# A change to a kernel

A Trainium2 kernel in raw Bass. Each change is traced through the code before it is run; then its result is given, and at the end why.

## The inputs

From the reference program:

~~~python
D_MODEL = 1024
BATCH = 1
SEQ = 256
DEPTH = 2
CHUNK = 64
D_PLE = 256
N_EVEN = (DEPTH + 1) // 2
N_ODD = DEPTH // 2
D_FF = 2816
A_HEADS = 8
A_KV_HEADS = 2
A_GROUP = A_HEADS // A_KV_HEADS
A_HEAD_DIM = 64
A_WIDTH = A_HEADS * A_HEAD_DIM
A_KV_WIDTH = A_KV_HEADS * A_HEAD_DIM
A_WINDOW = 128
A_PREV_CHUNKS = A_WINDOW // CHUNK
B_WIDTH = 512
B_BLOCKS = 8
B_BLOCK = B_WIDTH // B_BLOCKS
B_CONV = 4
RG_C = 8.0
AB_PROJ = A_WIDTH + 2 * A_KV_WIDTH + 2 * B_WIDTH
C_HEADS = 8
C_HEAD_DIM = 128
C_WIDTH = C_HEADS * C_HEAD_DIM
C_CONV = 4
C_PROJ = 4 * C_WIDTH + 2 * C_HEADS
DN_ALPHA = (2.0 * DEPTH) ** 0.25
DN_BETA = (8.0 * DEPTH) ** -0.25
LN_EPS = 1e-5
NORM_EPS = 1e-6
NEG = -1e30
GRID_W = 64
CTX_LEN = 256
HEAD_DIM = 64
A_GROUP_2 = A_HEADS // A_KV_HEADS
B_HEADS = 8
NA_ROWS = 8
NA_COLS = 16
Q_BLOCK = 128
ROPE_THETA = 10000.0
MLA_HEADS = 16
MLA_Q_LORA = 768
MLA_KV_LORA = 256
MLA_NOPE_DIM = 64
MLA_ROPE_DIM = 32
MLA_V_DIM = 64
CONV_WIDTH = 3
N_MOD = 6
EPS = 1e-6
def setup_inputs(seed=0):
    out = dict(first_inputs(seed))
    for name, value in second_inputs(seed + 1).items():
        if name != "x":
            out[name + "_2"] = value
    return out
def setup_inputs(seed=0):
    import zlib
    import numpy as np
    out = dict(_drawn_inputs(seed))
    spreads = {}
    factors = {'ple_bg': 8.0,
     'a_sinks': 8.0,
     'b_conv_b': 5.25,
     'b_ba': 8.0,
     'b_bx': 8.0,
     'c_norm_g': 8.0,
     'ctx_2': 5.83,
     'l0_q_gain_2': 8.0,
     'l0_k_gain_2': 8.0,
     'l0_rpb_2': 27.446,
     'l0_ln1_b_2': 2.795,
     'l0_conv_b_2': 8.0,
     'l0_ln2_b_2': 2.795,
     'l1_cq_gain_2': 8.0,
     'l1_ckv_gain_2': 8.0,
     'l1_w_uq_2': 5.629,
     'l1_ln1_b_2': 2.929,
     'l1_conv_b_2': 36.611,
     'l1_ln2_b_2': 2.867}
    for name, (base, spread) in spreads.items():
        noise = np.random.default_rng([zlib.crc32(name.encode()), seed]).standard_normal(out[name].shape)
        drawn = base * np.exp(spread * noise) if base else spread * noise
        out[name] = jnp.asarray(drawn.astype(out[name].dtype))
    for name, factor in factors.items():
        out[name] = (out[name] * factor).astype(out[name].dtype)
    return out
~~~

## The kernel

This version passes the check below. Parts that the changes do not touch are left out, as marked.

~~~python
from contextlib import ExitStack
import numpy as np
import concourse.bass as bass
from concourse import mybir
F32 = mybir.dt.float32
F32R = mybir.dt.float32r
ACT = mybir.ActivationFunctionType
ALU = mybir.AluOpType
AX = mybir.AxisListType
P = 128
D = 1024
KC = D // P
T = 256
F = 2816
NT = F // P
NPAIR = NT // 2
CH = 64
SLOT = 2048
# ... lines 19 to 22 left out
MLA_H, NOPE, ROPE = 16, 64, 32
CQ, CKV = 768, 256
# ... lines 25 to 62 left out
RING = 5
# ... lines 64 to 84 left out
TILES = []
# ... lines 86 to 88 left out
BUF = []
PREV = []
def _plan():
# ... lines 92 to 161 left out
    first, last, both = TILE0["c_k"], TILE0["c_out"] + 8, TILE0["l0"]
# ... lines 163 to 168 left out
        elif name in ("ab_in", "ple_g_0"):
# ... lines 170 to 181 left out
LNS = ["ab", "c", "l0_1x", "l0_1c", "l0_2x", "l0_2c", "l1_1", "l1_2"]
# ... lines 183 to 185 left out
LN_LATE = LNS[2:]
# ... lines 187 to 194 left out
LN_TO_PARTS = ["ffn1_0", "ab", "ffn2_0", "ffn1_1", "c", "ffn2_1", "l1_1"]
LN_GB = {name: (f"ln_g{k // 3}{k % 3}", f"ln_b{k // 3}{k % 3}") for k, name in enumerate(LN_TO_PARTS[0:6])}
LN_COLS = ["l0_1", "l0_2", "l1_1"]
# ... lines 198 to 208 stand in the diff
    def __init__(self, sem, names):
        self.sem, self.names, self.done = sem, list(names), 0
    def __call__(self, name):
# ... lines 212 to 218 left out
def build_program(nc, wstream, params, consts, xin, cin, pin, wab, crow, out):
    with ExitStack() as top:
# ... lines 221 to 223 left out
        def put(name, shape, dtype=F32, over=None):
            size = 4 * int(np.prod(shape))
            if over is None:
                at = place[0]
                place[0] += -(-size // 32) * 32
                assert place[0] <= nc.sbuf_usable_end, (name, place[0], nc.sbuf_usable_end)
            else:
                base, off = over
                at, room = spots[base]
                assert off + size <= room, (name, off, size, room)
                at += off
            spots[name] = (at, size)
            return nc.alloc_sbuf_tensor_at(name, [P] + list(shape), dtype, offset=at)
        spots = {}
        ring = put("ring", [RING, SLOT])
        XH = put("XH", [8192])
        X, H = put("X", [2, KC, T], over=("XH", 0)), put("H", [2, KC, T], over=("XH", 16384))
        xc = put("xc", [2, KC, 2, T], F32R, ("XH", 0))
        xc_whole = put("xc_whole", [2, KC, 2, T], over=("XH", 0))
        Z = put("Z", [2, KC, T])
        big = put("big", [17408])
# ... lines 245 to 252 left out
        PV = put("PV", [N_PCOL])
        CN = put("CN", [N_CCOL])
        MOD = put("MOD", [2, 48, 2])
# ... lines 256 to 266 left out
        free = put("free", [3296])
        ada_out = put("ada_out", [D], over=("free", 0))
        ps = top.enter_context(nc.psum_tensor("ps", [P, 8, 512], F32))
        def const(name):
            return CN[:, CCOL[name]:CCOL[name] + dict(CONSTS)[name]]
# ... lines 272 to 276 left out
        row = lambda b: ps[:, b, 0:T]
# ... lines 278 to 284 left out
        proj_done, raw_done = sem("proj_tile_done"), sem("raw_tile_done")
        gate_up_done, down_done = sem("gate_up_done"), sem("down_done")
        ada_done, in_cond = sem("ada_slot_done"), [sem("in_cond_x"), sem("in_cond_ctx")]
        x_high, x_low = sem("x_high_done"), sem("x_low_done")
# ... lines 289 to 295 left out
        ln_done, rstd_done, z_normed, eps_set = (sem(n) for n in ("ln_done", "rstd_done", "z_normed", "eps_set"))
# ... lines 297 to 299 left out
        ln_cols_made, h_made, low_whole = sem("ln_columns_made"), sem("h_made"), sem("low_whole")
# ... lines 301 to 328 left out
        def tile_of(i):
            n, down, half = TILES[i]
# ... lines 331 to 333 left out
        def parts_of(i):
            hi, lo = (fwh, fwl) if TILE0["l0"] <= i < TILE0["l1"] else (wh, wl)
# ... lines 336 to 342 left out
        def dve_low(i):
            hi, lo = parts_of(i)
# ... lines 345 to 353 left out
        def dve_low_half(i, h):
            hi, lo = parts_of(i)
# ... lines 356 to 362 left out
        def dve_xlow(name, src):
            k = 4 * XSPLITS.index(name)
            for q in range(4):
                c = slice(2 * q, 2 * q + 2)
                dve.wait_ge(x_high, k + q + 1)
                dve.tensor_tensor(xs[:, c, 1, :], src[:, c, :], xs[:, c, 0, :].bitcast(F32),
                                  ALU.subtract).then_inc(x_low, 1)
        def x_split(name):
            return x_low, 4 * (XSPLITS.index(name) + 1)
        def pe_tile(i, b, parts=None, x=xs):
            w = BUF[i]
            pe.wait_ge(low_part, i + 1)
            for c in range(KC):
                if parts is not None and c % 2 == 0:
                    pe.wait_ge(x_low, parts + c // 2 + 1)
# ... lines 378 to 381 left out
        def pe_wait_high(parts, c, normed=None):
            if normed is not None and c % 2 == 0:
                pe.wait_ge(x_even, 4 * LN_TO_PARTS.index(normed) + c // 2 + 1)
            elif c % 2 == (normed is not None):
                pe.wait_ge(x_high, parts + c // 2 + 1)
        def pe_three_tiles(i, banks, parts, x=xs, normed=None, third=None):
# ... lines 388 to 405 left out
            for c in range(KC):
                if c % 2 == 0:
                    pe.wait_ge(x_low, parts + c // 2 + 1)
# ... lines 409 to 412 left out
        def x_parts(name):
            return 4 * XSPLITS.index(name)
        def tile_done(i):
            name, value = TAKEN[i]
            return signal[name], value
# ... lines 418 to 448 left out
        def dve_plus_bias(layer, blocks, conds, ones_at):
# ... lines 450 to 452 left out
            bias = PV[:, b + blocks.start:b + blocks.stop].unsqueeze(2).broadcast_to([P, n, conds.stop])
# ... lines 454 to 460 left out
        def ln_half(name):
            return LN_HALF.get(name, 0)
        def ln_banks(name):
            return LN_BANKS.get(name, (4, 5))
        def ln_scratch(name):
            if LNS.index(name) < 2:
                return H[:, 1, 0:4, :], H[:, 0, :, :]
            return ln_sum[:, :, :], ln_sq[:, :, :]
        def ln_cols(name, c):
            n, j = LN_COLS.index(name[0:4]), ln_half(name)
            return (ln_col[:, n, k, c, j:j + 1] for k in range(2))
# ... lines 472 to 481 stand in the diff
                return (z_paired_pool, 2 * POOLED.index(name) + q + 1) if q < 2 else (z_paired, PAIR0[name] + q - 1)
            return z_paired, PAIR0[name] + q + 1
# ... lines 484 to 487 left out
        def pe_mean(name):
            for q in range(4):
                pe.wait_ge(*paired(name, q))
                mm = pe.matmul(row(ln_banks(name)[0]), mean, ln_scratch(name)[0][:, q, :], start=(q == 0), stop=(q == 3))
            mm.then_inc(mean_done, 1)
# ... lines 493 to 537 left out
        def dve_centre(name, q):
            if q == 0:
                dve.wait_ge(mean_done, LNS.index(name) + 1)
            z = z_pair(name, q)
            dve.tensor_tensor(z, z, spread(row(ln_banks(name)[0])), ALU.subtract).then_inc(centred, 1)
        def dve_square_pair(name, q):
            sq = ln_scratch(name)[1]
            dve.wait_ge(squared, 4 * LNS.index(name) + q + 1)
            dve.tensor_tensor(sq[:, 2 * q, :], sq[:, 2 * q, :], sq[:, 2 * q + 1, :], ALU.add
                              ).then_inc(squares_paired if name in CENTRED else two_squares, 1)
        def dve_scaled(name, q):
            if q == 0:
                dve.wait_ge(rstd_done, LNS.index(name) + 1)
            if name in MOMENTS:
                dve.wait_ge(less_mean, 4 * MOMENTS.index(name) + q + 1)
            z = z_pair(name, q)
            dve.tensor_tensor(z, z, spread(rstd[:, 0:T]), ALU.mult).then_inc(z_normed, 1)
        def dve_less_mean(name, q):
# ... lines 556 to 561 left out
            dve.tensor_tensor(z, z, spread(row(ln_banks(name)[0])), ALU.subtract).then_inc(less_mean, 1)
# ... lines 563 to 570 left out
        def dve_low_of_gained(name, q):
            dve.wait_ge(x_high, x_parts(X_AFTER[name]) + q + 1)
            dve.wait_ge(z_gained, 8 * LNS.index(name) + 2 * q + 2)
            for c in (2 * q, 2 * q + 1):
                low = dve.scalar_tensor_tensor(xs[:, c, 1, :], Z[:, 0, c, :], pcol(LN_GB[name][1], c),
# ... lines 576 to 582 stand in the diff
                dve.tensor_scalar(x_whole(name, c), Z[:, ln_half(name), c, :], g, b, ALU.mult,
                                  ALU.add).then_inc(low_whole, 1)
# ... lines 585 to 590 stand in the diff
            for t in ahead[0:1]:
                dve_low(t)
            for q in range(4):
                dve_centre(name, q)
            for q in range(4):
                dve_square_pair(name, q)
            for t in ahead[1:2]:
                dve_low(t)
            dve_scaled(name, 0)
            dve_scaled(name, 1)
            if name in X_AFTER:
                dve_modulated_low(name, 0)
            dve_scaled(name, 2)
            if name in X_AFTER:
                dve_modulated_low(name, 1)
            dve_scaled(name, 3)
            if name in X_AFTER:
                dve_modulated_low(name, 2)
                dve_modulated_low(name, 3)
        def dve_moments(name):
# ... lines 611 to 614 left out
            dve.tensor_tensor(lnv[:, 0:T], row(ln_banks(name)[1]), rstd[:, 0:T], ALU.subtract).then_inc(var_ready, 1)
# ... lines 616 to 635 left out
        def act_square(name, q):
            if name in CENTRED:
                act.wait_ge(centred, 4 * CENTRED.index(name) + q + 1)
            else:
                act.wait_ge(z_done, Z0[name] + 2 * q + 2)
            act.activation(ln_scratch(name)[1][:, 2 * q:2 * q + 2, :], z_pair(name, q), ACT.Square).then_inc(squared, 1)
        def act_factor(name):
            i, eps = LNS.index(name), int(LNS.index(name) >= 2)
            if name in CENTRED:
                act.wait_ge(var_done, i + 1)
                act.activation(lnv[:, 0:T], row(ln_banks(name)[1]), ACT.Ln, bias=ln_eps[:, eps:eps + 1]).then_inc(ln_done, 1)
            else:
                act.wait_ge(var_ready, MOMENTS.index(name) + 1)
                act.activation(lnv[:, 0:T], lnv[:, 0:T], ACT.Ln, bias=ln_eps[:, eps:eps + 1]).then_inc(ln_done, 1)
            act.wait_ge(ln_done, i + 1)
            act.activation(rstd[:, 0:T], lnv[:, 0:T], ACT.Exp, scale=-0.5).then_inc(rstd_done, 1)
        def act_x_high(name, c):
# ... lines 653 to 655 left out
            else:
                g, b = ln_cols(name, c)
                act.wait_ge(z_normed, 4 * LN_LATE.index(name) + c // 2 + 1)
                h = act.activation(x_target(name, 0, c), Z[:, ln_half(name), c, :], ACT.Identity, scale=g, bias=b)
            if c % 2:
                h.then_inc(x_high, 1)
# ... lines 662 to 689 left out
        def act_token_norm(name):
            n = TOKEN_LNS.index(name)
            act.preload_act_table_set("natural_log_exp_and_others")
            for j in range(2):
# ... lines 694 to 698 left out
                for of in (slice(0, 2 * T),) if j == 0 else (slice(0, T), slice(T, 2 * T)):
                    act.activation(tok_z[:, j, of], ps[:, 2 * j, of], ACT.Identity, scale=tok_rs[:, j, :],
                                   bias=tok_nmr[:, j, :]).then_inc(tok_low_half, 1)
            for c in range(KC):
                if c % 2 == 0:
                    act.wait_ge(tok_turned, 4 * n + c // 2 + 1)
                h = act.activation(xs[:, c, 0, :], turned(c), ACT.Identity, scale=pcol(LN_GB[name][0], c),
                                   bias=pcol(LN_GB[name][1], c))
# ... lines 707 to 758 left out
        def act_residual(name, c0=0, c1=KC):
            n, j = LN_COLS.index(name[0:4]), ln_half(name)
            if name in X_AFTER:
                act.wait_ge(*x_split(X_AFTER[name]))
                act.wait_ge(x_high, x_parts(X_AFTER[name]) + 4)
            else:
                act.wait_ge(h_made, KC)
            for c in range(c0, c1):
                z = act.activation(Z[:, j, c, :], Z[:, j, c, :], ACT.Identity, scale=ln_res[:, n, 0, c:c + 1],
                                   bias=ln_res[:, n, 1, c:c + 1])
            if c1 == KC:
                z.then_inc(z_scaled, 1)
# ... lines 771 to 1001 left out
        def pe_raw_tiles(section, first, n_tiles, kc, rhs, N, bank, per_slot=2, M=P):
            for t in range(n_tiles):
                n = AT[section, first + t // per_slot]
                if t % per_slot == 0:
                    pe.wait_ge(*loaded(n))
                w = slot(n)[:, 0:kc * per_slot * M].rearrange("p (c m) -> p c m", c=kc)
                at, b = (t % per_slot) * M, bank(t)
                for c in range(kc):
                    mm = pe.matmul(ps[0:M, b, 0:N], w[:, c, at:at + M], rhs(c), start=(c == 0), stop=(c == kc - 1))
                mm.then_inc(raw_done, 1)
# ... lines 1012 to 1191 left out
            pe_three_tiles(t0, BANK_ORDER[0:3], x_parts("ab"), normed="ffn1_0")
# ... lines 1193 to 1289 left out
            for i in tiles("ffn2_0", 4):
# ... lines 1291 to 1371 left out
            for i in tiles("ffn2_0", 4):
# ... lines 1373 to 1381 left out
        def dve_add_branch(section, name, t, coef, half=0):
# ... lines 1383 to 1519 left out
        E, M, Tm, L64 = L, P0, PT1, LT
        S = [None, put("c_S1", [8, P], over=("big", 40960)), put("c_S2", [8, P], over=("big", 45056)),
             put("c_S3", [8, P], over=("hsc", 0))]
# ... lines 1523 to 1547 left out
        both = lambda *names: [(n, g) for n in names for g in G2]
# ... lines 1549 to 1569 left out
            def tile(t):
                if t == 31:
                    pe.wait_ge(*c_o_a.at("ln0"))
                elif t >= 26:
                    pe.wait_ge(c_z_a, t - 25)
                elif t >= 4:
                    pe.wait_ge(c_conv, t - 3 if t < 12 else t - 1)
                pe_tile(t0 + t, C_BANK[t])
# ... lines 1578 to 1982 left out
            for i in tiles("ffn2_1", 4):
# ... lines 1984 to 2220 left out
                    dve_low(tiles("ffn2_1", 4)[0])
                elif t == 5:
                    dve_low(tiles("ffn2_1", 4)[1])
                    dve_low(tiles("ffn2_1", 4)[2])
                elif t == 6:
                    dve_low(tiles("ffn2_1", 4)[3])
# ... lines 2227 to 2239 left out
        E_SLOTS = [("l0_in", j) for j in range(9)] + [("l0_out", j) for j in range(4)]
# ... lines 2241 to 2270 left out
        def pe_slot_tile(s, half, b, hi, lo, ready=None, before=0, N=2 * T):
# ... lines 2272 to 2512 left out
        f_high, f_low, f_bank, f_down20 = sem("f_high"), sem("f_low"), sem("f_bank_done"), sem("f_down20_done")
# ... lines 2514 to 2517 left out
        last_tile = lambda m: B0 + m if m else B0 - 1
        def pe_both_ffn():
# ... lines 2520 to 2543 left out
            def last_down(j, k):
                i = last_tile(NPAIR * j + k)
                hi, lo = last_parts(NPAIR * j + k)
# ... lines 2547 to 2563 left out
            for c in range(KC):
                if c % 2 == 0:
                    pe.wait_ge(x_low, x_parts("l0_c") + c // 2 + 1)
# ... lines 2567 to 2587 left out
        def act_both_ffn():
            act.wait_ge(raw_done, RAW0["l0_out"] + 8)
# ... lines 2590 to 2599 left out
            act.wait_ge(raw_done, RAW0["l0_out"] + 16)
# ... lines 2601 to 2607 left out
            def hidden(t, ahead=()):
                k, n = t % 2, G0 + t
                act.wait_ge(gate_up_done, n + 1)
                act.activation(fcg[:, k, :, :], ps[:, 4 + 2 * k, :].rearrange("p (j n) -> p j n", j=2), ACT.Identity,
                               scale=pcol("l0_cw", NT + t), bias=pcol("l0_cb", t)).then_inc(conv_mid, 1)
# ... lines 2613 to 2620 left out
                act.activation(fh[:, k, :, :], buf[:, at, :, :], ACT.Copy).then_inc(hidden_high, 1)
            def last_high(m):
# ... lines 2623 to 2629 left out
                act.activation(next(last_parts(m)), buf[:, at:at + 2, j, :], ACT.Copy).then_inc(f_high, 1)
# ... lines 2631 to 2650 left out
            for m in range(1, 2 * NPAIR):
                if m + 2 < 2 * NPAIR:
                    last_high(m + 2)
                if m + 2 < 2 * NPAIR:
                    act_high(B0 + m + 2)
                k = m - NPAIR
                if k in (1, 2):
                    act_square("l0_2x", 2 * k - 2)
                    act_square("l0_2x", 2 * k - 1)
# ... lines 2660 to 2673 stand in the diff
            dve.scalar_tensor_tensor(z, y, MOD[:, 0, 40 + o, j:j + 1], z, ALU.mult, ALU.add).then_inc(z_done, 1)
        def dve_both_ffn():
            def branch(j, t):
                name = ("l0_1x", "l0_1c")[j]
# ... lines 2678 to 2706 left out
            def hidden(t, ahead=()):
# ... lines 2708 to 2723 left out
                dve.tensor_tensor(fl[:, k, :, :], buf[:, at, :, :], fh[:, k, :, :].bitcast(F32),
                                  ALU.subtract).then_inc(hidden_low, 1)
            def last_low(m):
                j, k = divmod(m, NPAIR)
                buf, at = hidden_of(2 * k)
                hi, lo = last_parts(m)
                dve.wait_ge(f_high, m + 1)
                dve.tensor_tensor(lo, buf[:, at:at + 2, j, :], hi.bitcast(F32), ALU.subtract).then_inc(f_low, 1)
# ... lines 2732 to 2759 left out
            dve.wait_ge(z_scaled, ZIN["l0_c"])
            dve.wait_ge(*tile_done(B0))
            for m in range(1, 2 * NPAIR):
# ... lines 2763 to 2775 left out
                if k == 0:
# ... lines 2777 to 2780 left out
                    dve.wait_ge(*tile_done(B0 + NPAIR - 1))
                    dve_last_branch(0, 6)
                    dve_last_branch(0, 7)
                    dve_pair("l0_2x", 3, z + 12)
                if k in (1, 2):
                    dve_centre("l0_2x", 2 * k - 2)
                    dve_centre("l0_2x", 2 * k - 1)
                if k in (3, 4):
                    dve_square_pair("l0_2x", 2 * k - 6)
# ... lines 2790 to 2795 stand in the diff
            dve_last_branch(1, 4)
            dve_last_branch(1, 5)
            dve_pair("l0_2c", 2, z + 14)
            dve.wait_ge(*tile_done(B0 + 2 * NPAIR - 1))
            dve_last_branch(1, 6)
            dve_last_branch(1, 7)
            dve_pair("l0_2c", 3, z + 16)
# ... lines 2803 to 2816 stand in the diff
                    + [f"v{s}{t}" for s in range(2) for t in range(4)])
        m_v_ = Steps(sem("m_vector"), ["eps0", "cq", "cql", "eps1", "ckv", "ckvl", "krot", "k_rope"]
                     + [f"qn{t}" for t in range(8)] + ["qrope0", "qrope1"] + [f"kn{t}" for t in range(8)]
                     + ["qrope2", "qrope3", "q_rope"])
        k_spread = sem("m_k_rope_spread")
        m_p = Steps(sem("m_tensor"), ["sum0", "sum1", "rot"] + [f"qrot{t}" for t in range(4)])
        m_scale = float((NOPE + ROPE) ** -0.5)
# ... lines 2824 to 2828 left out
                               stop=True)
            return mm
        att_m = dict(name="m", n=16, G=2, scores=m_scores, sink=None, pb=hsc_pb, pt=H_pt,
# ... lines 2832 to 2841 stand in the diff
        def m_parts(s, kc, width):
            return (w[:, 0:kc * width].rearrange("p (c m) -> p c m", c=kc)
# ... lines 2844 to 2850 stand in the diff
            elif s == 8:
                act.wait_ge(*raw_tile("l1_uq", 11))
            elif s == 9:
                act.wait_ge(*raw_tile("l1_ukv", 15))
            elif s == 10:
                act.wait_ge(scored, ATT0["m"] + 16)
            elif s == 11:
                act.wait_ge(valued, ATT0["m"] + 16)
# ... lines 2859 to 2865 stand in the diff
                                    m_wh[M_PLACE[s]][:, at].bitcast(F32), ALU.subtract)
            if halves[-1]:
                low.then_inc(m_w_low, 1)
        def act_y_high(q):
# ... lines 2870 to 2872 left out
            act.activation(m_yh[:, c, :], m_y[:, c, :], ACT.Copy).then_inc(m_y_high, 1)
        def dve_y_low(q):
            dve.wait_ge(m_y_high, q + 1)
# ... lines 2876 to 2915 stand in the diff
                if t >= 4:
                    pe.wait_ge(*m_a.at(f"qn{t - 4}"))
                    pe.wait_ge(*m_v_.at(f"qn{t - 4}"))
                return t % 4
            for t in range(8):
                tile(t // 2, (t % 2) * P, bank_qn(t), 6, m_cqh, m_cql, T, 2 * P)
# ... lines 2922 to 2927 left out
            for t in range(4):
                pe.wait_ge(*m_a.at(f"qr{t}"))
                pe.matmul(ps[:, 4 + t, 0:T], const("rot"), m_qr[:, t, :], start=True, stop=True).then_inc(*m_p(f"qrot{t}"))
# ... lines 2931 to 2934 left out
                    pe.wait_ge(*m_v_.at(f"kn{t - 4}"))
                return t % 4
# ... lines 2937 to 2943 stand in the diff
                    if s_ == 0:
                        pe.wait_ge(*m_a.at(f"kn{4 + tt}"))
# ... lines 2946 to 2953 left out
                    mm.then_inc(raw_done, 1)
# ... lines 2955 to 2958 left out
            for t in range(8):
                if t >= 4:
                    pe.wait_ge(z_done, Z0["l1_1"] + t - 3)
                tile(8 + t // 2, (t % 2) * P, t % 4, KC, m_yh, m_yl, T, 2 * P, m_y_low if t == 0 else None)
        def act_odd_mixer():
            R_IN = RAW0["l1_in"]
            def rsqrt(i, N):
                act.wait_ge(*m_v_.at(f"eps{i}"))
# ... lines 2967 to 2982 stand in the diff
            for q in range(3):
                act.activation(m_cqh[:, 2 * q:2 * q + 2, :], m_cq[:, 2 * q:2 * q + 2, :], ACT.Copy).then_inc(*m_a(f"cqh{q}"))
            for t in range(2):
                act.wait_ge(raw_done, R_IN + 7 + t)
                act.activation(m_ckv_sq[:, t, :], ps[:, 2 + t, :], ACT.Square)
                act.activation(m_ckv[:, t, :], ps[:, 2 + t, :], ACT.Copy).then_inc(*m_a(f"ckv{t}"))
            act.wait_ge(raw_done, R_IN + 9)
            act.activation(m_kr[0:ROPE, :], ps[0:ROPE, 0, :], ACT.Copy).then_inc(*m_a("kr"))
# ... lines 2991 to 2993 left out
            for c in range(2):
                act.activation(m_ckvh[:, c, :], m_ckv[:, c, :], ACT.Copy).then_inc(*m_a(f"ckvh{c}"))
            act_m_high(3)
            for t in range(8):
                act.wait_ge(*raw_tile("l1_uq", t))
                act.activation(m_q[0:NOPE, 2 * t, :], ps[0:64, t % 4, 0:T], ACT.Copy,
                               scale=m_scale).then_inc(*m_a(f"qn{t}"))
                if t % 2:
                    act_m_high(4 + t // 2)
            for t in range(4):
                act.wait_ge(*raw_tile("l1_uq", 8 + t))
                act.activation(m_qr[:, t, :], row(t % 4), ACT.Copy, scale=m_scale).then_inc(*m_a(f"qr{t}"))
            for t in range(8):
                act.wait_ge(*raw_tile("l1_ukv", t))
                act.activation(m_k[0:NOPE, 2 * t, :], ps[0:64, t % 4, :], ACT.Copy).then_inc(*m_a(f"kn{t}"))
            for s_ in range(2):
                for tt in range(4):
                    act.wait_ge(*raw_tile("l1_ukv", 8 + 4 * s_ + tt))
                    act.activation(m_v[:, tt, s_ * 512:(s_ + 1) * 512], ps[:, tt, :],
                                   ACT.Copy).then_inc(*m_a(f"v{s_}{tt}"))
            idle = lambda: None
            act_attention(att_m, beside=[idle] * 2 + [lambda: act_m_high(8)] + [idle] * 3 + [lambda: act_m_high(9)] + [idle] * 9
                          + [lambda q=q: act_y_high(q) for q in range(3)])
            act_m_high(10)
# ... lines 3018 to 3028 stand in the diff
                dve.tensor_scalar(m_rq[:, i, 0:N], ps[:, 4 + i, 0:N], 1.0 / (n * P), 1e-6, ALU.mult,
                                  ALU.add).then_inc(*m_v_(f"eps{i}"))
                dve.wait_ge(*m_a.at(f"rs{i}"))
                for c in range(n):
                    s = dve.scalar_tensor_tensor(dst[:, c, :], dst[:, c, :], pcol(gain, c), m_rq[:, i, 0:N], ALU.mult,
                                                 ALU.mult)
                s.then_inc(*m_v_(name))
                if name == "cq":
# ... lines 3037 to 3042 left out
                    dve_m_low(1)
                else:
                    dve_m_low(2)
                    for c in range(2):
                        dve.wait_ge(*m_a.at(f"ckvh{c}"))
# ... lines 3048 to 3054 stand in the diff
            dve.tensor_tensor(kr, kr, m_tmp[0:ROPE, :], ALU.add).then_inc(*m_v_("k_rope"))
            for t in range(8):
# ... lines 3057 to 3063 left out
            def rope(t):
# ... lines 3065 to 3067 left out
                dve.tensor_tensor(m_qr[:, t, :], m_qr[:, t, :], m_tmp[:, :], ALU.add).then_inc(*m_v_(f"qrope{t}"))
# ... lines 3069 to 3089 left out
                    dve_low(tiles("l1", 4)[t - 2])
# ... lines 3091 to 3115 left out
        def act_program():
            act_ffn(0, "ffn1_0", X[:, 0], after=tiles("ab_in"), late=third("ab_in"))
# ... lines 3118 to 3123 left out
            act_ffn(1, "ffn2_0", None, ahead=4, after=tiles("ple_g_0"), late=third("ple_g_0"))
            act_token_norm("ffn2_0")
            act_ple(0)
            act_ffn(2, "ffn1_1", X[:, 0], ahead=4, after=tiles("c_k"), late=third("c_k"))
# ... lines 3128 to 3132 left out
            act.dma_start(X[:, 1, :, :], cin).then_inc(in_ctx, 16)
            act_ffn(3, "ffn2_1", None, ahead=4, after=tiles("ple_g_1"), late=third("ple_g_1"))
# ... lines 3135 to 3140 left out
            for i in tiles("l1", 4):
# ... lines 3142 to 3147 left out
            for c in range(0, KC, 2):
                act.wait_ge(z_normed, 4 * LN_LATE.index("l1_2") + c // 2 + 1)
                act.activation(X[:, 0, c, :], Z[:, 0, c, :], ACT.Identity, scale=pcol("l1_ln2g", c),
                               bias=pcol("l1_ln2b", c)).then_inc(out_even, 1)
        def dve_program():
# ... lines 3153 to 3155 left out
            half = lambda c: 0.5
            dve_ffn(0, "ffn1_0", X[:, 0], half, after=tiles("ab_in"), late=third("ab_in"))
# ... lines 3158 to 3161 left out
            dve_ffn(1, "ffn2_0", None, half, ahead=4, after=tiles("ple_g_0"), late=third("ple_g_0"))
            dve_token_norm("ffn2_0")
            dve_ple(0)
            dve_ffn(2, "ffn1_1", X[:, 0], half, ahead=4, after=tiles("c_k"), late=third("c_k"))
# ... lines 3166 to 3168 left out
            dve_ffn(3, "ffn2_1", None, half, ahead=4, after=tiles("ple_g_1"), late=third("ple_g_1"))
# ... lines 3170 to 3193 left out
        def sp_program():
            for q in range(4):
                sp.dma_start(X[:, 0, 2 * q:2 * q + 2, :], xin[:, 2 * q:2 * q + 2, :]).then_inc(in_x[q], 16)
                if q % 2:
                    half = slice(SLOT // 2 * (q // 2), SLOT // 2 * (q // 2 + 1))
# ... lines 3199 to 3220 left out
def _slots(dst, w, width):
    f = _features(w)
    for j in range(0, w.shape[1], width):
        part = f[:, :, j:j + width].reshape(P, -1)
        dst[j // width, :, 0:part.shape[1]] = part
def _ffn_slots(dst, wg, wu, wd):
    for p in range(NPAIR):
        for j in range(2):
            cols = slice((2 * p + j) * P, (2 * p + j + 1) * P)
            dst[3 * p + j] = _features(np.concatenate([wg[:, cols], wu[:, cols]], axis=1)).reshape(P, -1)
        dst[3 * p + 2] = _features(wd[p * 2 * P:(p + 1) * 2 * P, :]).reshape(P, -1)
def _both_ffn_slots(dst, wg, wu, wd):
    for p in range(NPAIR):
        cols = slice(p * 2 * P, (p + 1) * 2 * P)
# ... lines 3235 to 3249 left out
def _neighbourhood(rpb):
# ... lines 3251 to 3253 left out
    rows, cols = k // 64 - q // 64 + 7, np.where(inside, k % 64 - q % 64 + 15, 31)
# ... lines 3255 to 3257 left out
def _rope_tables(dim, copies):
    pos = np.arange(T)
    rows, cols = (pos // 64).astype(np.float32), (pos % 64).astype(np.float32)
# ... lines 3261 to 3265 left out
def _consts():
    c = np.zeros((P, N_CCOL), np.float32)
    def put(name, a):
        n = dict(CONSTS)[name]
        c[:, CCOL[name]:CCOL[name] + n] = a[:, 0:n]
# ... lines 3271 to 3276 left out
    rot = np.zeros((P, P))
# ... lines 3278 to 3292 left out
def _layout(x):
    w = np.zeros((N_ROWS, P, SLOT), np.float32)
    def rows(name):
        return w[ROW[name]:ROW[name] + dict(STREAM)[name]]
# ... lines 3297 to 3308 left out
        at = (1, 0, 1)[u]
# ... lines 3310 to 3316 left out
    _slots(rows("c_g"), c_in[:, 4 * D:], 16)
    for name, at in (("c_q", 0), ("c_k", D), ("c_v", 2 * D), ("c_z", 3 * D)):
        _slots(rows(name), c_in[:, at:at + D], 2 * P)
    _slots(rows("c_out"), x["c_w_out"][0], 2 * P)
    _slots(rows("l0_in"), x["l0_w_in_2"][:, _pair_heads(1792)], 2 * P)
# ... lines 3322 to 3328 stand in the diff
    ukv = x["l1_w_ukv_2"].reshape(CKV, MLA_H, 128)
    _slots(rows("l1_ukv")[0:1], ukv[:, :, 0:64].reshape(CKV, -1), D)
    _slots(rows("l1_ukv")[1:2], ukv[:, :, 64:].reshape(CKV, -1), D)
    _slots(rows("l1_out"), x["l1_w_out_2"], 2 * P)
    pv = np.zeros((P, N_PCOL), np.float32)
    def put(name, a):
        a = np.asarray(a).reshape(-1, P).T
        pv[:, PCOL[name]:PCOL[name] + a.shape[1]] = a
# ... lines 3337 to 3357 left out
    both = np.stack([x["c_2"][0], x["c_ctx_2"]])
# ... lines 3359 to 3363 left out
    for which, name in enumerate(("b_wa", "b_wx")):
# ... lines 3365 to 3381 left out
~~~

## The check

Each version is built for the chip and then run in the instruction-level simulator with its race detector on. The run must end, and the outputs must be finite and agree with the reference within bounds. A version can fail by a data race, a semaphore race, a deadlock, NaN or inf, wrong values, a read of memory that it has not written, or a refusal by the build. The simulator fills memory that was never written with NaN and refuses most reads of bytes that still belong to an earlier tile.

## Change 1, to the kernel above

~~~diff
--- before.py
+++ after.py
@@ -198,11 +198,11 @@
 X_MADE = TOKEN_LNS
 LN_AB = {"ffn2_0": "ab", "ffn2_1": "c"}
 X_AFTER = {"ffn1_0": "ab", "ab": "ffn2_0", "ffn2_0": "ple0", "ffn1_1": "c", "c": "ffn2_1", "ffn2_1": "ple1",
-           "l0_1x": "l0_x", "l0_1c": "l0_c", "l1_1": "l1"}
+           "l0_1x": "l0_x", "l0_1c": "l0_c", "l0_2x": "o_x", "l0_2c": "o_c", "l1_1": "l1"}
 FFN_LN = {"l1": "l1_2"}
 ZIN = {k: i + 1 for i, k in enumerate(["ab", "ffn2_0", "c", "ffn2_1", "even", "l0_x", "l0_c",
                                        "odd", "l1"])}
-XSPLITS = ["ffn1_0", "ab", "ab2", "ffn2_0", "ple0", "ffn1_1", "c", "c2", "ffn2_1", "ple1", "l0_x", "l0_c", "l1"]
+XSPLITS = ["ffn1_0", "ab", "ab2", "ffn2_0", "ple0", "ffn1_1", "c", "c2", "ffn2_1", "ple1", "l0_x", "l0_c", "o_x", "o_c", "l1"]
 ATT = [("ab", 8), ("e", 32), ("f", 16), ("m", 32)]
 ATT0 = {"ab": 0, "e": 4, "f": 20, "m": 28}
 class Steps:
@@ -472,10 +472,14 @@
         def x_target(name, part, c):
             if name in ("l0_1x", "l0_1c"):
                 return xc[:, ln_half(name), c, part, :]
+            if name in ("l0_2x", "l0_2c"):
+                return xc[:, 1 - ln_half(name), c, part, :]
             return xs[:, c, part, :]
         def x_whole(name, c):
             if name in ("l0_1x", "l0_1c"):
                 return xc_whole[:, ln_half(name), c, 1, :]
+            if name in ("l0_2x", "l0_2c"):
+                return xc_whole[:, 1 - ln_half(name), c, 1, :]
             return xs_whole[:, c, 1, :]
         def paired(name, q):
             if name in POOLED:
@@ -576,7 +580,7 @@
                                                xs[:, c, 0, :].bitcast(F32), ALU.add, ALU.subtract)
             low.then_inc(x_low, 1)
         def dve_modulated_low(name, q):
-            k = x_parts(X_AFTER[name]) // 4 - XSPLITS.index("l0_x")
+            k = ("l0_1x", "l0_1c", "l1_1").index(name)
             for c in (2 * q, 2 * q + 1):
                 g, b = ln_cols(name, c)
                 dve.wait_ge(z_normed, 4 * LN_LATE.index(name) + q + 1)
@@ -585,6 +589,21 @@
             dve.wait_ge(x_high, x_parts(X_AFTER[name]) + q + 1)
             dve.wait_ge(low_whole, 8 * k + 2 * q + 2)
             c = slice(2 * q, 2 * q + 2)
+            dve.tensor_tensor(x_target(name, 1, c), x_whole(name, c), x_target(name, 0, c).bitcast(F32),
+                              ALU.subtract).then_inc(x_low, 1)
+        def act_modulated_parts(name, q):
+            n = KC * ln_half(name)
+            for c in (2 * q, 2 * q + 1):
+                g, b = ln_cols(name, c)
+                act.wait_ge(z_normed, 4 * LN_LATE.index(name) + q + 1)
+                act.activation(x_whole(name, c), Z[:, ln_half(name), c, :], ACT.Identity, scale=g,
+                               bias=b).then_inc(h_made, 1)
+            c = slice(2 * q, 2 * q + 2)
+            act.wait_ge(h_made, n + 2 * q + 2)
+            act.activation(x_target(name, 0, c), x_whole(name, c), ACT.Copy).then_inc(x_high, 1)
+        def dve_low_of_modulated(name, q):
+            c = slice(2 * q, 2 * q + 2)
+            dve.wait_ge(x_high, x_parts(X_AFTER[name]) + q + 1)
             dve.tensor_tensor(x_target(name, 1, c), x_whole(name, c), x_target(name, 0, c).bitcast(F32),
                               ALU.subtract).then_inc(x_low, 1)
         def dve_layer_norm(name, ahead=()):
@@ -2660,14 +2679,10 @@
                 if k == 5:
                     act_factor("l0_2x")
                 if 6 <= k < 10:
-                    act_modulated("l0_2x", 2 * (k - 6))
-                    act_modulated("l0_2x", 2 * (k - 6) + 1)
-            act_residual("l0_2x")
-        def act_modulated(name, c):
-            g, b = ln_cols(name, c)
-            act.wait_ge(z_normed, 4 * LN_LATE.index(name) + c // 2 + 1)
-            act.activation(H[:, ln_half(name), c, :], Z[:, ln_half(name), c, :], ACT.Identity, scale=g,
-                           bias=b).then_inc(h_made, 1)
+                    act_modulated_parts("l0_2x", k - 6)
+                if k == 8:
+                    act_m_high(-5)
+            act_m_high(-4)
         def dve_last_branch(j, o):
             y = ps[:, o, j * T:(j + 1) * T] if o < 4 else ps[:, 4 + 2 * j + (o - 4) // 2, (o % 2) * T:(o % 2 + 1) * T]
             z = Z[:, j, o, :]
@@ -2790,6 +2805,10 @@
                     dve_square_pair("l0_2x", 2 * k - 5)
                 if 6 <= k < 10:
                     dve_scaled("l0_2x", k - 6)
+                if 7 <= k < 10:
+                    dve_low_of_modulated("l0_2x", k - 7)
+            dve_m_low(-5)
+            dve_low_of_modulated("l0_2x", 3)
             dve_pair("l0_2c", 0, z + 6)
             dve_pair("l0_2c", 1, z + 8)
             dve.wait_ge(f_bank, 2)
@@ -2803,14 +2822,15 @@
         m_q, m_k = put("m_q", [MLA_H, T], over=("big", 0)), put("m_k", [MLA_H, 2 * T], over=("big", 16384))
         m_v = put("m_v", [4, MLA_H * 64], over=("big", 49152))
         m_y = put("m_y", [8, T], over=("X", 8192))
-        m_cq, m_cq_sq = m_y[:, 0:6, :], X[:, 0, 0:6, :]
-        m_cqh, m_cql = put("m_cqh", [6, T], F32R, ("XH", 0)), put("m_cql", [6, T], F32R, ("XH", 8192))
+        m_cq, m_cq_sq = put("m_cq", [6, T], over=("big", 0)), put("m_cq_sq", [6, T], over=("big", 6144))
+        m_cqh, m_cql = put("m_cqh", [6, T], F32R, ("Z", 8192)), put("m_cql", [6, T], F32R, ("free", 6144))
         m_ckvh, m_ckvl = put("m_ckvh", [2, 2 * T], F32R, ("hsc", 0)), put("m_ckvl", [2, 2 * T], F32R, ("hsc", 4096))
         m_yh, m_yl = put("m_yh", [8, T], F32R, ("big", 40960)), put("m_yl", [8, T], F32R, ("XH", 8192))
         two = lambda buf: buf[:, :, :].rearrange("p (a b) n -> p a (b n)", a=2)
         m_ckv, m_ckv_sq, m_rq = two(sg), two(hT), two(cg)
-        m_kr, m_qr, m_tmp = (put(n, s, over=("free", o)) for n, s, o in
-                             (("m_kr", [2 * T], 0), ("m_qr", [4, T], 2048), ("m_tmp", [T], 6144)))
+        m_kr, m_qr = (put(n, s, over=("free", o)) for n, s, o in
+                             (("m_kr", [2 * T], 0), ("m_qr", [4, T], 2048)))
+        m_tmp = put("m_tmp", [T], over=("Z", 14336))
         m_a = Steps(sem("m_scalar"), [f"cq{t}" for t in range(6)] + ["ln0", "rs0", "cqh0", "cqh1", "cqh2", "ckv0", "ckv1", "kr",
                                                                           "ln1", "rs1", "ckvh0", "ckvh1"]
                     + [f"qn{t}" for t in range(8)] + [f"qr{t}" for t in range(4)] + [f"kn{t}" for t in range(8)]
@@ -2832,10 +2852,12 @@
                      v=lambda i, hh, g, k: m_v[:, k, 64 * (2 * (i % 8) + g):64 * (2 * (i % 8) + g) + 64],
                      o=lambda i: m_y[:, i % 8:i % 8 + 1, (i // 8) * P:(i // 8 + 1) * P])
         M_SLOTS = ([("l1_uq", j, 12 * P) for j in range(6)] + [("l1_ukv", j, 2 * KC * P) for j in range(2)]
-                   + [("l1_out", j, 2 * KC * P) for j in range(4)])
+                   + [("l1_out", j, 2 * KC * P) for j in range(4)]
+                   + [("l1_in", j, (2 if j < 4 else 1) * KC * P) for j in range(5)])
         m_wh = [put(f"m_wh{n}", [SLOT], F32R, at) for n, at in enumerate(
-            (("big", 49152), ("big", 57344), ("XH", 16384), ("XH", 24576), ("XH", 0), ("big", 16384)))]
-        M_PLACE = (0, 1, 2, 3, 0, 1, 2, 3, 4, 3, 5, 0)
+            (("big", 49152), ("big", 57344), ("XH", 16384), ("XH", 24576), ("XH", 0), ("big", 16384), ("big", 24576),
+             ("big", 32768), ("big", 40960)))] + [put("m_wh9", [KC * P], F32R, ("big", 65536))]
+        M_PLACE = (0, 1, 2, 3, 0, 1, 2, 3, 4, 3, 5, 0, 5, 6, 7, 8, 9)
         m_w_high, m_w_low, m_y_high, m_y_low = sem("m_w_high"), sem("m_w_low"), sem("m_y_high"), sem("m_y_low")
         def m_load(s):
             return FIRST[M_SLOTS[s][0]] + M_SLOTS[s][1]
@@ -2844,7 +2866,11 @@
                     for w in (m_wh[M_PLACE[s]], ring_low[:, m_load(s) % RING, :]))
         def act_m_high(s):
             act.wait_ge(*loaded(m_load(s)))
-            if 2 <= s < 4:
+            if s == -5:
+                act.wait_ge(f_low, 18)
+            elif -4 < s < 0:
+                act.wait_ge(*tile_done(last_tile(2 * NPAIR - 1)))
+            elif 2 <= s < 4:
                 act.wait_ge(*raw_tile("l1_in", 8))
             elif 4 <= s < 8:
                 act.wait_ge(*raw_tile("l1_uq", 2 * (s - 4) + 1))
@@ -2859,7 +2885,7 @@
             n = M_SLOTS[s][2]
             act.activation(m_wh[M_PLACE[s]][:, 0:n], slot(m_load(s))[:, 0:n], ACT.Copy).then_inc(m_w_high, 1)
         def dve_m_low(s, halves=(0, 1)):
-            dve.wait_ge(m_w_high, s + 1)
+            dve.wait_ge(m_w_high, s + 6)
             n = M_SLOTS[s][2] // 2
             at = slice(halves[0] * n, (halves[-1] + 1) * n)
             low = dve.tensor_tensor(ring_low[:, m_load(s) % RING, at], slot(m_load(s))[:, at],
@@ -2876,40 +2902,59 @@
             c = slice(2 * q, 2 * q + 2)
             dve.tensor_tensor(m_yl[:, c, :], m_y[:, c, :], m_yh[:, c, :].bitcast(F32), ALU.subtract).then_inc(m_y_low, 1)
         def pe_odd_mixer():
-            pe.wait_ge(h_made, KC)
-            half, both = lambda c: H[:, 0, c, :], lambda c: H[:, :, c, :]
+            half = lambda part: xc[:, 1, :, part, :]
+            both = lambda part: xc[:, :, :, part, :].rearrange("p j c n -> p c j n")
             def total(sq, n, N, b, name):
                 for c in range(n):
                     mm = pe.matmul(ps[:, b, 0:N], ones, sq[:, c, :], start=(c == 0), stop=(c == n - 1))
                 mm.then_inc(*m_p(name))
-            def tile(s, at, b, kc, hi, lo, N, width, ready=None):
+            def tile(s, at, b, kc, hi, lo, N, width, ready=None, before=0):
                 w_hi, w_lo = m_parts(s, kc, width)
-                pe.wait_ge(m_w_low, s + 1)
+                pe.wait_ge(m_w_low, s + 6)
                 for c in range(kc):
                     if ready is not None and c % 2 == 0:
-                        pe.wait_ge(ready, c // 2 + 1)
-                    pe.matmul(ps[:, b, 0:N], w_hi[:, c, at:at + P], hi[:, c, :], start=(c == 0), stop=False)
-                    pe.matmul(ps[:, b, 0:N], w_lo[:, c, at:at + P], hi[:, c, :], start=False, stop=False)
-                    mm = pe.matmul(ps[:, b, 0:N], w_hi[:, c, at:at + P], lo[:, c, :], start=False, stop=(c == kc - 1))
+                        pe.wait_ge(ready, before + c // 2 + 1)
+                    pe.matmul(ps[:, b, 0:N], w_hi[:, c, at:at + P], hi[:, c], start=(c == 0), stop=False)
+                    pe.matmul(ps[:, b, 0:N], w_lo[:, c, at:at + P], hi[:, c], start=False, stop=False)
+                    mm = pe.matmul(ps[:, b, 0:N], w_hi[:, c, at:at + P], lo[:, c], start=False, stop=(c == kc - 1))
                 mm.then_inc(raw_done, 1)
-            def bank_cq(t):
-                if t == 1:
-                    pe_mean("l0_2c")
+            def first_two_tiles():
+                w_hi, w_lo = m_parts(-5, KC, 2 * P)
+                cols = (slice(0, P), slice(P, 2 * P))
+                pe.wait_ge(m_w_high, 1)
+                for c in range(KC):
+                    if c % 2 == 0:
+                        pe.wait_ge(x_high, x_parts("o_x") + c // 2 + 1)
+                    for t in range(2):
+                        pe.matmul(row(t), w_hi[:, c, cols[t]], half(0)[:, c, :], start=(c == 0), stop=False)
+                pe.wait_ge(m_w_low, 1)
+                for c in range(KC):
+                    for t in range(2):
+                        pe.matmul(row(t), w_lo[:, c, cols[t]], half(0)[:, c, :], start=False, stop=False)
+                pe_mean("l0_2c")
+                for c in range(KC):
+                    if c % 2 == 0:
+                        pe.wait_ge(x_low, x_parts("o_x") + c // 2 + 1)
+                    for t in range(2):
+                        mm = pe.matmul(row(t), w_hi[:, c, cols[t]], half(1)[:, c, :], start=False, stop=(c == KC - 1))
+                        if c == KC - 1:
+                            mm.then_inc(raw_done, 1)
+            first_two_tiles()
+            for t in range(2, 6):
                 if t == 3:
                     pe_variance("l0_2c")
                 if t >= 4:
                     pe.wait_ge(*m_a.at(f"cq{t - 4}"))
-                return t % 4
-            pe_raw_tiles("l1_in", 0, 6, KC, half, T, bank_cq)
+                tile(t // 2 - 5, (t % 2) * P, t % 4, KC, half(0), half(1), T, 2 * P)
+            tile(-2, 0, 2, KC, both(0), both(1), 2 * T, 2 * P, x_low, x_parts("o_c"))
             pe.wait_ge(*m_a.at("cq5"))
             total(m_cq_sq, 6, T, 4, "sum0")
-            pe.wait_ge(h_made, 2 * KC)
-            pe_raw_tiles("l1_in", 3, 2, KC, both, 2 * T, lambda t: 2 + t)
-            pe_raw_tiles("l1_in", 4, 1, KC, both, 2 * T, lambda t: 0, per_slot=1, M=ROPE)
+            tile(-2, P, 3, KC, both(0), both(1), 2 * T, 2 * P)
+            tile(-1, 0, 0, KC, both(0), both(1), 2 * T, P)
             pe.wait_ge(*m_a.at("ckv1"))
             total(m_ckv_sq, 2, 2 * T, 5, "sum1")
             pe.wait_ge(*m_a.at("kr"))
-            pe.matmul(ps[0:ROPE, 6, 0:T], const("rot")[0:ROPE, 0:ROPE], m_kr[0:ROPE, 0:T], start=True,
+            pe.matmul(ps[0:ROPE, 6, 0:T], const("rot")[0:ROPE, 0:ROPE], m_kr[0:ROPE, T:2 * T], start=True,
                       stop=True).then_inc(*m_p("rot"))
             pe.wait_ge(*m_v_.at("cql"))
             def bank_qn(t):
@@ -2937,7 +2982,7 @@
             for t in range(8):
                 tile(6, t * P, bank_kn(t), 2, m_ckvh, m_ckvl, 2 * T, D)
             w_hi, w_lo = m_parts(7, 2, D)
-            pe.wait_ge(m_w_low, 8)
+            pe.wait_ge(m_w_low, 13)
             for s_ in range(2):
                 cols = slice(512 * s_, 512 * s_ + 512)
                 for tt in range(4):
@@ -2967,16 +3012,28 @@
                 act.activation(m_rq[:, i, 0:N], m_rq[:, i, 0:N], ACT.Ln).then_inc(*m_a(f"ln{i}"))
                 act.wait_ge(*m_a.at(f"ln{i}"))
                 act.activation(m_rq[:, i, 0:N], m_rq[:, i, 0:N], ACT.Exp, scale=-0.5).then_inc(*m_a(f"rs{i}"))
-            for t in range(6):
+            def cq(t):
                 act.wait_ge(raw_done, R_IN + t + 1)
                 act.activation(m_cq_sq[:, t, :], row(t % 4), ACT.Square)
                 act.activation(m_cq[:, t, :], row(t % 4), ACT.Copy).then_inc(*m_a(f"cq{t}"))
-                if t == 0:
-                    for q in range(4):
-                        act_square("l0_2c", q)
-                if t == 2:
-                    act_factor("l0_2c")
+            act_m_high(-3)
+            for q in range(4):
+                act_square("l0_2c", q)
+            cq(0)
+            cq(1)
+            act_m_high(-2)
+            cq(2)
+            act_factor("l0_2c")
+            act_m_high(-1)
+            cq(3)
+            act_modulated_parts("l0_2c", 0)
+            act_modulated_parts("l0_2c", 1)
+            cq(4)
+            act_modulated_parts("l0_2c", 2)
+            act_modulated_parts("l0_2c", 3)
+            cq(5)
             act_m_high(0)
+            act_residual("l0_2x")
             rsqrt(0, T)
             act_m_high(1)
             act.wait_ge(*m_v_.at("cq"))
@@ -3018,11 +3075,18 @@
             act_y_high(3)
             act_m_high(11)
         def dve_odd_mixer():
-            dve_layer_norm("l0_2c")
-            for c in range(KC):
-                g, b = ln_cols("l0_2c", c)
-                dve.wait_ge(z_normed, 4 * LN_LATE.index("l0_2c") + c // 2 + 1)
-                dve.tensor_scalar(H[:, 1, c, :], Z[:, 1, c, :], g, b, ALU.mult, ALU.add).then_inc(h_made, 1)
+            dve_m_low(-4)
+            for q in range(4):
+                dve_centre("l0_2c", q)
+            for q in range(4):
+                dve_square_pair("l0_2c", q)
+            dve_m_low(-3)
+            for q in range(4):
+                dve_scaled("l0_2c", q)
+            dve_m_low(-2)
+            for q in range(4):
+                dve_low_of_modulated("l0_2c", q)
+            dve_m_low(-1)
             for i, (name, dst, N, n, gain) in enumerate((("cq", m_cq, T, 6, "cq_gain"),
                                                          ("ckv", m_ckv, 2 * T, 2, "ckv_gain"))):
                 dve.wait_ge(*m_p.at(f"sum{i}"))
@@ -3048,7 +3112,7 @@
                         low = dve.tensor_tensor(m_ckvl[:, c, :], m_ckv[:, c, :], m_ckvh[:, c, :].bitcast(F32), ALU.subtract)
                     low.then_inc(*m_v_("ckvl"))
             dve.wait_ge(*m_p.at("rot"))
-            kr = m_kr[0:ROPE, 0:T]
+            kr = m_kr[0:ROPE, T:2 * T]
             vdone(dve.tensor_tensor(m_tmp[0:ROPE, :], ps[0:ROPE, 6, 0:T], const("sinM")[0:ROPE, :], ALU.mult))
             dve.tensor_tensor(kr, kr, const("cosM")[0:ROPE, :], ALU.mult).then_inc(*m_v_("krot"))
             dve.wait_ge(*m_v_.at("krot"))
@@ -3322,7 +3386,7 @@
     rows("rpb")[:] = _neighbourhood(x["l0_rpb_2"])
     _slots(rows("l0_out"), x["l0_w_out_2"][_pair_heads(512)], 2 * P)
     _slots(rows("l1_in")[0:4], x["l1_w_in_2"][:, 0:CQ + CKV], 2 * P)
-    _slots(rows("l1_in")[4:5], x["l1_w_in_2"][:, CQ + CKV:], ROPE)
+    _slots(rows("l1_in")[4:5], np.tile(x["l1_w_in_2"][:, CQ + CKV:], (1, P // ROPE)), P)
     uq = x["l1_w_uq_2"].reshape(CQ, MLA_H, NOPE + ROPE)
     _slots(rows("l1_uq")[0:4], uq[:, :, 0:NOPE].reshape(CQ, -1), 2 * P)
     _slots(rows("l1_uq")[4:6], uq[:, :, NOPE:].reshape(CQ, -1), 2 * P)
~~~

### Trace

**Step 1, hunks.** 
- `X_AFTER`/`XSPLITS`: add `o_x`, `o_c` before `l1`; this shifts `x_high`/`x_low` counts.
- `x_target`/`x_whole`: `l0_2x` goes to `xc[:,1]`, `l0_2c` to `xc[:,0]`.
- `dve_modulated_low`: `k` now comes from an explicit tuple.
- New `act_modulated_parts` (`h_made`, `x_high`) and `dve_low_of_modulated` (`x_low`).
- FFN tails: `act_modulated` goes; `act_m_high(-5)`, `(-4)`, `dve_m_low(-5)` come in; `act_residual("l0_2x")` moves.
- Buffers: `m_cq`, `m_cq_sq` to big; `m_cqh`, `m_tmp` to Z; `m_cql` to free; `m_wh6`..`m_wh9`.
- `m_w_high`/`m_w_low` waits move by 5.
- `pe_odd_mixer`: split tiles, banks 0 to 6; rope key columns become `T:2*T`.
- ACT and DVE mixers are reordered; the last `l1_in` slot is tiled to 128 columns.

**Step 2, spaces.** big is 17408*4 = 69632 bytes. `m_wh9` is 1024*4 = 4096 at 65536, ending at 69632 exactly. Places 5 to 8 cover 16384..49152; place 1 ends at 65536. `m_cq` is 0..6144 and `m_cq_sq` 6144..12288. Z is 16384 bytes: `m_cqh` 8192..14336, `m_tmp` 14336..15360, both inside `Z[:,1]`. free is 13184 bytes: `m_kr` 0..2048, `m_qr` to 6144, `m_cql` to 12288. Everything fits.

**Step 3, semaphore indices.** `M_SLOTS` has 17 entries, so -5..-1 are `l1_in` 0..4 at places 5, 6, 7, 8, 9. ACT issues -5, -4, -3, -2, -1, 0, so slot s makes `m_w_high` s+6. `dve_m_low` waits s+6; DVE issues the same order, so `m_w_low` also becomes s+6, and slot 7 gives 13, as written. `x_high`/`x_low` get four each for `o_x`, then `o_c`, then `l1`. `low_whole` keeps 0, 1, 2 through the tuple. `h_made` runs 1..8 and then 9..16, all from ACT.

**Step 4, is `act_m_high(-4)` unguarded?** `if s == -5: act.wait_ge(f_low, 18)` and `elif -4 < s < 0` both exclude -4. It writes big 24576..32768, where FFN hidden tiles may lie; the layout is left out. It is issued after the loop. There ACT has passed k = 9, `act_modulated_parts("l0_2x", 3)`, which waits the fourth `z_normed`. That comes from `dve_scaled("l0_2x", 3)` in DVE's m = 20. VectorE is strict FIFO in the Trainium skill's TensorE page, so the lows DVE issued earlier precede it. The printed ACT side runs two ahead (`last_high(m + 2)`); where DVE calls `last_low` is left out. At k = 8 that `z_normed` has not been seen, which fits -5 having an explicit wait. No failure shows on the printed lines. -3, -2 and -1 wait on the final FFN tile.

**Step 5, does `act_m_high(-5)` deadlock?** At m = 19 ACT has already issued `last_high(21)` and `act_high(B0 + 21)`, placed earlier in the iteration. DVE at k = 9 needs `x_high` q = 2, which ACT gives at k = 8 just before `act_m_high(-5)`. DVE at k = 8 needs q = 1 from ACT's k = 7. `dve_m_low(-5)` and q = 3 stand after the DVE loop. No cycle.

**Step 6, `act_modulated_parts`.** q = 0: c = 0, 1 written to the part-1 bytes, wait `h_made` 2, Copy to part 0, `x_high` +1. q = 3: wait 8; for `l0_2c` with n = 8, wait 16. DVE waits that `x_high`, so ACT's read is over before the in-place subtract. `xc[:,1]` is XH 16384..32768. The old code wrote only `H[:,0]`, 16384..24576, this early. Whether 24576..32768 holds anything then cannot be seen (`last_parts` storage is left out); the visible tenant is the `l0_1c` split, whose gate and up matmuls precede the last downs.

**Step 7, `first_two_tiles`.** Banks 0 and 1 hold two groups, interleaved but in different banks, so neither `start` clears the other's bits. Does DVE still read ctx sums there? The k == 0 line `dve_pair("l0_2x", 3, z + 12)` counts 12 finished branches: eight for x plus four others, consistent with ctx 0..3. PE enters on `x_high` of `o_x`, which follows DVE's k = 6. `pe_mean` sits between; its bank cannot be 0, since the old code ran it after tile 0 had filled bank 0. It waits the `l0_2c` pairs, which DVE makes after `dve_m_low(-5)`. `raw_done` rises twice at c = 7, so tiles 1 and 2 are counted in order.

**Step 8, the middle of the mixer.** ACT: -3, squares, cq0, cq1, -2, cq2, factor, -1, cq3, parts, cq4, parts, cq5. DVE: low -4, centre, square pairs, low -3, scaled, low -2, lows, low -1. PE t = 2 needs `m_w_low` 2; t = 3 runs the variance, which needs square pairs; `act_factor` follows; `dve_scaled` needs only `m_w_low` 3's predecessors. t = 4 waits 3 and cq0, t = 5 waits cq1. Each dependency points backwards.

**Step 9, bank 2 without cq5.** `tile(-2, 0, 2, ...)` now stands before `pe.wait_ge(*m_a.at("cq5"))`, and ACT's cq2 reads bank 2. Could they meet? The tile waits `m_w_low` 4, from `dve_m_low(-2)`, after `dve_scaled("l0_2c")`, after `rstd_done` from `act_factor`, which ACT issues after `cq(2)`. ScalarE is strict FIFO, so the read is complete. Banks 3 and 0 come after cq5, which covers cq3 and cq4.

**Step 10, reused memory.** `m_cqh` overwrites `Z[:,1]` after ACT's own modulated reads; `m_tmp` lands in chunk 6 after DVE has waited all `o_c` highs. `act_residual("l0_2x")` touches `Z[:,0]` only, after `z_normed`. `m_q` overwrites `m_cq` only after a `l1_uq` tile, which PE issues after `cql`. Place 2 at XH 16384 waits raw tile 8 of `l1_in`, the last reader of `xc`. Other tenants of free 7168..12288 are not printed.

**Step 11, values.** `both` puts ctx (j = 0) in columns 0..T and x in T..2T. Rope now turns `m_kr[..., T:2*T]`, the x keys; K and V come from the same `m_ckv`, so both permute alike and attention sums over all keys. Whether `m_scores` indexes by column is left out. The last slot is `[D, 128]` after the tile; ACT copies 1024 columns and only rows 0..31 are read. `hi[:, c]` yields [P, 2, T] or [P, T], matching 512 or 256 outputs.

**Step 12, weighing.** No printed line yields a race, a cycle or a wrong index. The riskiest access is the bank 2 write before cq5, closed by `pe.wait_ge(m_w_low, s + 6)` through `act_factor`. Among what remains open is unprinted layout around places 5 and 6 and the upper half of H. The forecast is a pass.

Verdict before the run: it passes the check (chance of passing: 77 in 100).

### Result

The version passed the check. It also gave the right result on a Trainium2 chip.

## Why change 1 passed

A near version failed with a data race:

~~~text
RaceCondition: Single-core race (core 0)
WRITE(m_k_173) without proper synchronization with prior op READ(m_cqh_178) which is PE instruction #11815, but this WRITE is only synchronized with PE instructions through #11759.
Prior Instruction I-13166 :  PE Matmult out=[dt.float32@ps_set+1536:[[4096, 128], [1, 256]]] in=[dt.float32r@m_cqh_178_set:[[1536, 128], [1, 256]], dt.float32r@ring_low_152_set+8320:[[10240, 128], [1, 128]]] start_tensor_calc=False stop_tensor_calc=False tile_size=(128, 128) tile_position=(0, 0) 
[cut]
~~~

From that version to this one:

~~~diff
--- before.py
+++ after.py
@@ -2824,11 +2824,12 @@
         m_y = put("m_y", [8, T], over=("X", 8192))
         m_cq, m_cq_sq = put("m_cq", [6, T], over=("big", 0)), put("m_cq_sq", [6, T], over=("big", 6144))
-        m_cqh, m_cql = put("m_cqh", [6, T], F32R, ("big", 16384)), put("m_cql", [6, T], F32R, ("big", 24576))
+        m_cqh, m_cql = put("m_cqh", [6, T], F32R, ("Z", 8192)), put("m_cql", [6, T], F32R, ("free", 6144))
         m_ckvh, m_ckvl = put("m_ckvh", [2, 2 * T], F32R, ("hsc", 0)), put("m_ckvl", [2, 2 * T], F32R, ("hsc", 4096))
         m_yh, m_yl = put("m_yh", [8, T], F32R, ("big", 40960)), put("m_yl", [8, T], F32R, ("XH", 8192))
         two = lambda buf: buf[:, :, :].rearrange("p (a b) n -> p a (b n)", a=2)
         m_ckv, m_ckv_sq, m_rq = two(sg), two(hT), two(cg)
-        m_kr, m_qr, m_tmp = (put(n, s, over=("free", o)) for n, s, o in
-                             (("m_kr", [2 * T], 0), ("m_qr", [4, T], 2048), ("m_tmp", [T], 6144)))
+        m_kr, m_qr = (put(n, s, over=("free", o)) for n, s, o in
+                             (("m_kr", [2 * T], 0), ("m_qr", [4, T], 2048)))
+        m_tmp = put("m_tmp", [T], over=("Z", 14336))
         m_a = Steps(sem("m_scalar"), [f"cq{t}" for t in range(6)] + ["ln0", "rs0", "cqh0", "cqh1", "cqh2", "ckv0", "ckv1", "kr",
                                                                           "ln1", "rs1", "ckvh0", "ckvh1"]
~~~

The weak place is where the split query latents lie while `m_k` is written. In the near version `m_cqh` was at `("big", 16384)` and `m_cql` at `("big", 24576)`. `m_k` covers big 16384 to 49152, so it lay over both.

The message's read is PE #11815: bank 3 (1536/512), weights `ring_low` +8320, which is ring row 4 plus 128 columns, and chunk 0 of `m_cqh`. That fits tile t = 3 of `tile(t // 2, (t % 2) * P, ...)`. Three tiles of 18 matmuls make 54, so the second matmul of the fourth tile is the 56th query matmul, and 11815 less 11759 is 56. #11759 is therefore likely the `rot` matmul.

The writer is not named. It is likely the key-rope spread into `m_k` that follows `k_rope`; those lines are left out. Its chain starts at `m_p.at("rot")`, which PE signals before the query tiles.

Now `("Z", 8192)` and `("free", 6144)` take the two halves out of `m_k`. `m_tmp` moved to `("Z", 14336)`, exactly where `m_cqh` ends, because its old place at free 6144 is now under `m_cql`. The original kernel had both halves in `XH`, also outside `m_k`.

The deciding rule, that an overlapping write needs an order after every read, comes from the message.

The trace in hindsight. The forecast was right, but the reasons closed only part of the risk: step 10 placed `m_cqh` without comparing it with `m_k`, the overlap that broke the near version. The checks that held were step 9's chain for bank 2 and step 10's overwrite of `Z[:,1]`.

Step 8 is false in "`dve_scaled` needs only `m_w_low` 3's predecessors": it first waits `rstd_done`, which comes from `act_factor`, as step 9 says.

Step 7 ruled out bank 0 for `pe_mean` from the old order but did not rule out bank 1, also open across it; the pass settles that for this build. Steps 4 and 6 rested on left-out layout, and step 10 left free 7168 to 12288 open; the simulator found no race there. The run on a chip gave the right result.

To carry over. When a change moves operands over a larger buffer, find each write of that buffer that overlaps them and comes after they are written, and the last instruction of the reading engine that it waits for, and check that every read of the moved operand is that instruction or an earlier one.
